# A change to a kernel

A Trainium2 kernel in raw Bass for eight cores. Each change is traced through the code before it is run; then its result is given, and at the end why.

## The inputs

From the reference program:

~~~python
D_MODEL = 1024
BATCH = 8
SEQ = 2048
DEPTH = 1
DEC_BATCH = 128
DEC_SEQ = 1
PAST_LEN = 16384
PAGE_SIZE = 128
LRU_WIDTH = 768
N_LRU_BLOCKS = 6
LRU_BLOCK = LRU_WIDTH // N_LRU_BLOCKS
LRU_CONV = 4
LRU_C = 8.0
SC_WIDTH = 768
SC_GROUPS = 6
SC_CONV = 3
N_MEM = 256
XA_HEADS = 4
XA_HEAD_DIM = 128
XA_WIDTH = XA_HEADS * XA_HEAD_DIM
N_BRANCH = 3
EPS = 1e-6
IN_COLS = 2 * LRU_WIDTH + 4 * SC_WIDTH + 2 * XA_WIDTH + N_BRANCH * D_MODEL
SPLIT_POINTS = (
    LRU_WIDTH,
    2 * LRU_WIDTH,
    2 * LRU_WIDTH + SC_WIDTH,
    2 * LRU_WIDTH + 2 * SC_WIDTH,
    2 * LRU_WIDTH + 3 * SC_WIDTH,
    2 * LRU_WIDTH + 4 * SC_WIDTH,
    2 * LRU_WIDTH + 4 * SC_WIDTH + XA_WIDTH,
    2 * LRU_WIDTH + 4 * SC_WIDTH + 2 * XA_WIDTH,
)
kernel_name = "hawk_shortconv_memxattn_step"
def setup_inputs(seed: int = 0) -> dict:
    key = jax.random.key(seed)
    ks = jax.random.split(key, 32)
    f32 = jnp.float32
    nrm = lambda k, shape, s: (jax.random.normal(k, shape, f32) * s)
    x_prompt = nrm(ks[0], (BATCH, SEQ, D_MODEL), 1.0)
    x_sample = nrm(ks[1], (DEC_BATCH, DEC_SEQ, D_MODEL), 1.0)
    cache_mem_k = nrm(ks[2], (DEPTH, DEC_BATCH, N_MEM, XA_HEADS, XA_HEAD_DIM), 1.0)
    cache_mem_v = nrm(ks[3], (DEPTH, DEC_BATCH, N_MEM, XA_HEADS, XA_HEAD_DIM), 1.0)
    state_lru_h = nrm(ks[4], (DEPTH, DEC_BATCH, LRU_WIDTH), 0.5)
    state_lru_conv = nrm(ks[5], (DEPTH, DEC_BATCH, LRU_CONV - 1, LRU_WIDTH), 1.0)
    state_sconv = nrm(ks[6], (DEPTH, DEC_BATCH, SC_CONV - 1, SC_WIDTH), 1.0)
    mem_prompt = nrm(ks[7], (BATCH, N_MEM, D_MODEL), 1.0)
    norm_g = 1.0 + nrm(ks[8], (DEPTH, D_MODEL), 0.02)
    mem_norm_g = 1.0 + nrm(ks[9], (DEPTH, D_MODEL), 0.02)
    w_in = nrm(ks[10], (DEPTH, D_MODEL, IN_COLS), D_MODEL ** -0.5)
    lru_conv_w = nrm(ks[11], (DEPTH, LRU_CONV, LRU_WIDTH), LRU_CONV ** -0.5)
    lru_conv_b = nrm(ks[12], (DEPTH, LRU_WIDTH), 0.01)
    lru_wa = nrm(ks[13], (DEPTH, N_LRU_BLOCKS, LRU_BLOCK, LRU_BLOCK), LRU_BLOCK ** -0.5)
    lru_ba = nrm(ks[14], (DEPTH, LRU_WIDTH), 0.01)
    lru_wx = nrm(ks[15], (DEPTH, N_LRU_BLOCKS, LRU_BLOCK, LRU_BLOCK), LRU_BLOCK ** -0.5)
    lru_bx = nrm(ks[16], (DEPTH, LRU_WIDTH), 0.01)
    a_c = jax.random.uniform(ks[17], (DEPTH, LRU_WIDTH), f32, 0.9, 0.999)
    a0 = a_c ** (1.0 / LRU_C)
    lru_lambda = jnp.log(a0) - jnp.log1p(-a0)
    lru_wo = nrm(ks[18], (DEPTH, LRU_WIDTH, D_MODEL), LRU_WIDTH ** -0.5)
    sconv_w = nrm(ks[19], (DEPTH, SC_CONV, SC_WIDTH), SC_CONV ** -0.5)
    sconv_wo = nrm(ks[20], (DEPTH, SC_WIDTH, D_MODEL), SC_WIDTH ** -0.5)
    xa_wk = nrm(ks[21], (DEPTH, D_MODEL, XA_WIDTH), D_MODEL ** -0.5)
    xa_wv = nrm(ks[22], (DEPTH, D_MODEL, XA_WIDTH), D_MODEL ** -0.5)
    xa_wo = nrm(ks[23], (DEPTH, XA_WIDTH, D_MODEL), XA_WIDTH ** -0.5)
    w_out = nrm(ks[24], (DEPTH, D_MODEL, D_MODEL), D_MODEL ** -0.5)
    final_norm_g = 1.0 + nrm(ks[25], (D_MODEL,), 0.02)
    return {
        "x_prompt": x_prompt, "x_sample": x_sample,
        "cache_mem_k": cache_mem_k, "cache_mem_v": cache_mem_v,
        "state_lru_h": state_lru_h, "state_lru_conv": state_lru_conv,
        "state_sconv": state_sconv, "mem_prompt": mem_prompt,
        "norm_g": norm_g, "mem_norm_g": mem_norm_g, "w_in": w_in,
        "lru_conv_w": lru_conv_w, "lru_conv_b": lru_conv_b,
        "lru_wa": lru_wa, "lru_ba": lru_ba, "lru_wx": lru_wx, "lru_bx": lru_bx,
        "lru_lambda": lru_lambda, "lru_wo": lru_wo,
        "sconv_w": sconv_w, "sconv_wo": sconv_wo,
        "xa_wk": xa_wk, "xa_wv": xa_wv, "xa_wo": xa_wo,
        "w_out": w_out, "final_norm_g": final_norm_g,
    }
~~~

## The kernel

This version passes the check below. Parts that the changes do not touch are left out, as marked.

~~~python
import itertools
import math
from contextlib import ExitStack
import numpy as np
import concourse.bass as bass
import concourse.mybir as mybir
from concourse.bass_utils import run_bass_kernel_spmd
F32 = mybir.dt.float32
BF16 = mybir.dt.bfloat16
AF = mybir.ActivationFunctionType
ALU = mybir.AluOpType
AX = mybir.AxisListType
NCORES = 8
T = 2048
TS = 16
TT = T + TS
D = 1024
KC = 8
W = 768
NCH = 6
NM = 256
XW = 512
IN_COLS = 8704
EPS = 1e-6
SCALE = 1.0 / math.sqrt(128.0)
C_LX, C_LG, C_SB, C_SCG, C_SH, C_SG, C_Q, C_QG, C_MG = 0, 768, 1536, 2304, 3072, 3840, 4608, 5120, 5632
JORD = (1, 5, 0, 2, 3, 4, 6, 7)
EXTRA = (("g", 0), ("g", 1), ("q", 2), ("g", 2), ("q", 3), ("g", 3))
def weight_plan():
    def blk(c):
        return ("in", c)
# ... lines 32 to 36 left out
    for n in range(NCH):
        plan.append((f"A{n}", [blk(C_LX + n * 128), blk(C_LG + n * 128)]))
        plan.append((f"G{n}", [blk(C_SG + n * 128), extra[n]]))
        plan.append((f"B{n}", [blk(C_SCG + n * 128), blk(C_SH + n * 128)]))
    for j in JORD:
        plan.append((f"Mg{j}", [blk(C_MG + x * 1024 + j * 128) for x in range(3)]))
        plan.append((f"Mo{j}", [("lwo", j), ("swo", j), ("xwo", j)]))
    plan.append(("xo0", [("xwo", j) for j in range(4)]))
    plan.append(("xo1", [("xwo", j) for j in range(4, 8)]))
    return plan
PIECE = {"in": (8, 128), "lwo": (6, 128), "swo": (6, 128), "xwo": (4, 128)}
WPLAN = weight_plan()
WL_N = sum(128 * PIECE[kind][0] * PIECE[kind][1] for _, ps in WPLAN for kind, _ in ps)
NSLOT = 4
SLOT_E = 3072
class Tok:
    __slots__ = ("name", "w", "r", "over")
    def __init__(self, name="", over=()):
        self.name = name
        self.w = None
        self.r = {}
        self.over = list(over)
class Stream:
    def __init__(self, key, sem):
        self.key = key
        self.sem = sem
        self.cnt = 0
        self.seen = {}
        self.ops = []
        self.pending = False
class Sched:
    def __init__(self, nc):
        self.nc = nc
        self.sems = {}
        self.streams = {}
        self.dma_cnt = {}
    def add_stream(self, key, sem):
        self.sems[key] = sem
        self.streams[key] = Stream(key, sem)
    def add_dma_sem(self, key, sem):
        self.sems[key] = sem
        self.dma_cnt[key] = 0
    def _needs(self, st, reads, writes):
        needs = {}
        def need(ev):
            if ev is None:
                return
            k, v = ev
            if needs.get(k, 0) < v:
                needs[k] = v
# ... lines 87 to 116 left out
        def run(eng, waits=waits, fn=fn, inc=inc):
            for k, v in waits:
                eng.wait_ge(sems[k], v)
            ins = fn(eng)
            if inc:
                ins.then_inc(sem, 1)
# ... lines 123 to 129 left out
    def dma(self, key, semkey, out, in_, reads=(), writes=(), nowait=False, after=(), **kw):
        st = self.streams[key]
        waits = [] if nowait else self._needs(st, list(reads) + list(after), writes)
        self.dma_cnt[semkey] += 16
        ev = (semkey, self.dma_cnt[semkey])
        sems = self.sems
        def run(eng, waits=waits):
            for k, v in waits:
                eng.wait_ge(sems[k], v)
            eng.dma_start(out=out, in_=in_, **kw).then_inc(sems[semkey], 16)
        st.ops.append(run)
        for t in writes:
            t.w = ev
            t.r = {}
        for t in reads:
            if t.r.get(semkey, 0) < ev[1]:
                t.r[semkey] = ev[1]
    def wait_dma(self, keys, semkey):
        v = self.dma_cnt[semkey]
        sems = self.sems
        for k in keys:
            st = self.streams[k]
            if v and st.seen.get(semkey, 0) < v:
                st.seen[semkey] = v
                st.ops.append(lambda eng, v=v: eng.wait_ge(sems[semkey], v))
# ... lines 155 to 172 left out
            def run(eng, waits=waits):
                for kk, v in waits:
                    eng.wait_ge(sems[kk], v)
# ... lines 176 to 180 left out
        def mk(key):
            def body(eng):
                for o in ss[key].ops:
                    o(eng)
            return body
# ... lines 186 to 190 left out
def build_program():
    nc = bass.Bass("TRN2", target_bir_lowering=False)
    def din(name, shape):
        return nc.dram_tensor(name, shape, F32, kind="ExternalInput").ap()
    def dout(name, shape):
        return nc.dram_tensor(name, shape, F32, kind="ExternalOutput").ap()
# ... lines 197 to 210 left out
    qsd = nc.dram_tensor("qsd", [TS, XW], BF16, kind="Internal").ap()
# ... lines 212 to 219 left out
    with es:
        def sb(name, shape, dt):
            return es.enter_context(nc.sbuf_tensor(name, shape, dt))
# ... lines 223 to 236 left out
        SIT = SIT_t[:].rearrange("p (n s b) -> p n s b", n=NCH, s=8)
# ... lines 238 to 240 left out
        SO = SO_t[:].rearrange("p (a b) -> p a b", a=NCH)
# ... lines 242 to 244 left out
        RW = 26120
        R = sb("R", [128, RW], F32)
        def carve(off_b, nelem, dt):
            assert off_b % 4 == 0
            if dt == F32:
                assert off_b // 4 + nelem <= RW, (off_b, nelem)
                return R[:, off_b // 4: off_b // 4 + nelem]
            assert nelem % 2 == 0 and off_b // 4 + nelem // 2 <= RW, (off_b, nelem)
            return R[:, off_b // 4: off_b // 4 + nelem // 2].bitcast(BF16)
        SLOT_B = SLOT_E * 2
        Z0 = NSLOT * SLOT_B
        O_WAB = Z0
        O_LXP = O_WAB + 3072
        O_XC = O_LXP + 8208
        O_SCG = O_XC + 8192
        O_CINP = O_SCG + 4096
        O_THR = O_CINP + 8208
        O_THI = O_THR + 8192
        O_A2 = O_THI + 8192
        O_KT = O_A2 + 8192
        O_VB = O_KT + 2048
        O_QT = O_VB + 2048
        O_PTE = O_QT + 8192
        O_RD = O_PTE + 4096
        O_QS = O_RD + 4096
        O_SQG = O_QS + 1024
        assert O_SQG + 2048 <= RW * 4
        PP = [es.enter_context(nc.psum_tensor(f"PP{i}", [128, 1024], F32)) for i in range(3)]
        PQ = es.enter_context(nc.psum_tensor("PQ", [128, 1024], F32))
        PS, PX = PQ[:, 0:512], PQ[:, 512:1024]
# ... lines 275 to 278 left out
        S = Sched(nc)
        for k in ["pe", "act", "dve", "pool", "sp"]:
            S.add_stream(k, es.enter_context(nc.semaphore("s_" + k)))
        NXB = 9
        NXR = 16
        dsem_names = (["cst", "wab", "wkv", "out", "wo", "fg", "prm", "kv0", "kv1"] + [f"x{i}" for i in range(NXB)] + [f"k{i}" for i in range(2)] + ["qb0", "qb1", "qsd"]
                      + [f"v{i}" for i in range(6)] + [f"ws{i}" for i in range(NSLOT)] + [f"fl{i}" for i in range(NXR)]
                      + [f"yo{i}" for i in range(5)] + [f"xq{i}" for i in range(1, NXB)])
        for k in dsem_names:
            S.add_dma_sem(k, es.enter_context(nc.semaphore("d_" + k)))
        block = es.enter_context(nc.Block())
        state = {"pp": 0}
        def next_pp():
            i = state["pp"] % 3
            state["pp"] += 1
            return PP[i], tPP[i]
        slots = [carve(i * SLOT_B, SLOT_E, BF16) for i in range(NSLOT)]
        tslot = [Tok(f"slot{i}") for i in range(NSLOT)]
        wtiles, WT = [], {}
        w_off = 0
        for name, ps in WPLAN:
# ... lines 300 to 304 left out
            assert e_off <= SLOT_E, e_off
            WT[name] = len(wtiles)
            wtiles.append((w_off, e_off, lst))
            w_off += 128 * e_off
        wstate = {"issued": 0, "cap": WT["B5"]}
        def w_issue_upto(i, after=()):
            while wstate["issued"] <= min(i, wstate["cap"], len(wtiles) - 1):
                j = wstate["issued"]
                sl = j % NSLOT
                off, width, _ = wtiles[j]
                src = wl[off:off + 128 * width].rearrange("(p e) -> p e", p=128)
                S.dma("pool", f"ws{sl}", slots[sl][:, 0:width], src, writes=[tslot[sl]], after=after)
                wstate["issued"] += 1
        def w_get(name):
            i = WT[name]
            assert wstate["issued"] > i, name
            sl = i % NSLOT
            views = []
            for (off, kc, ncols) in wtiles[i][2]:
                v = slots[sl][:, off:off + kc * ncols].rearrange("p (k c) -> p k c", k=kc)
                views.append([v[:, k, :] for k in range(kc)])
            return views, tslot[sl]
        def mm_group(out_ap, pairs, reads, wtok, last_inc=True):
            n = len(pairs)
            for i, (l, r) in enumerate(pairs):
                S.op("pe", lambda e, l=l, r=r, i=i: e.matmul(out_ap, l, r, start=(i == 0), stop=(i == n - 1)),
                     reads=reads, writes=[wtok], inc=(last_inc and i == n - 1))
        HALF = 1024
# ... lines 333 to 335 left out
        NT = len(tiles)
        t_uTi = [Tok(f"uT{i}") for i in range(17)]
        t_uTh = [Tok("uTh0"), Tok("uTh1")]
        def u_toks(lo, hi):
            if lo >= T:
                return [t_uTi[16]]
            return t_uTi[lo // 128: hi // 128]
        def unit(lhs, arr, lo, reads):
            pp, tk = next_pp()
            for b in range(2):
                pairs = [(lhs[k], arr[:, k, lo + b * 512: lo + (b + 1) * 512]) for k in range(len(lhs))]
                mm_group(pp[:, b * 512:(b + 1) * 512], pairs, reads, tk, last_inc=(b == 1))
            return pp, tk
        def uunit(lhs, h, wtk):
            return unit(lhs, uT, h * HALF, [wtk] + u_toks(h * HALF, (h + 1) * HALF))
        def samp_mm(out_ap, lhs, wtk, bank_tok, inc=True):
            mm_group(out_ap, [(lhs[k], uT[:, k, T:TT]) for k in range(KC)], [wtk, t_uTi[16]], bank_tok, last_inc=inc)
# ... lines 353 to 374 left out
        def x_load(ti, after=(), queue="sp"):
            src, nr, kind, c0 = tiles[ti]
            S.dma(queue, f"x{ti % NXB}" if queue == "sp" else f"xq{ti}", xbuf[ti % NXB][0:nr, :], src, writes=[t_x[ti % NXB]], after=after)
        def n_sq(ti):
            src, nr, kind, c0 = tiles[ti]
            xb_, tx = xbuf[ti % NXB], t_x[ti % NXB]
            S.op("act", lambda e, xb_=xb_, nr=nr, ti=ti: e.activation(out=junk[0:nr, :], in_=xb_[0:nr, :], func=AF.Square,
                                                                      accum_out=stat[0:nr, ti:ti + 1]),
                 reads=[tx, t_stat], writes=[t_st0[ti], t_junk])
            S.op("act", lambda e, nr=nr, ti=ti: e.activation(out=stat[0:nr, ti:ti + 1], in_=stat[0:nr, ti:ti + 1], func=AF.Sqrt,
                                                             scale=1.0 / D, bias=epst[0:nr, 0:1]),
                 reads=[t_st0[ti], t_eps], writes=[t_st0[ti]])
        def n_scale(ti):
            src, nr, kind, c0 = tiles[ti]
            xb_, tx = xbuf[ti % NXB], t_x[ti % NXB]
            xn_, txn = xnb[ti % 4], t_xn[ti % 4]
            S.op("dve", lambda e, nr=nr, ti=ti: e.reciprocal(out=stat[0:nr, ti:ti + 1], in_=stat[0:nr, ti:ti + 1]),
                 reads=[t_st0[ti]], writes=[t_st0[ti]])
            S.op("dve", lambda e, xb_=xb_, xn_=xn_, nr=nr, ti=ti: e.tensor_scalar(out=xn_[0:nr, :], in0=xb_[0:nr, :],
                                                                                scalar1=stat[0:nr, ti:ti + 1], scalar2=None,
                                                                                op0=ALU.mult),
                 reads=[tx, t_st0[ti]], writes=[txn])
        def n_tr(ti):
            src, nr, kind, c0 = tiles[ti]
            xn_, txn = xnb[ti % 4], t_xn[ti % 4]
            bankb, tbank = (PXb, tPX) if ti % 2 == 0 else (PSb, tPS)
            for kc in range(KC):
                S.op("pe", lambda e, xn_=xn_, nr=nr, kc=kc, bankb=bankb: e.transpose(bankb[:, kc * 128: kc * 128 + nr],
                                                                                    xn_[0:nr, kc * 128:(kc + 1) * 128],
                                                                                    identb[0:nr, 0:nr]),
                     reads=[txn, t_identb], writes=[tbank], inc=(kc == KC - 1))
        def n_copy(ti):
            src, nr, kind, c0 = tiles[ti]
            bankb, tbank = (PXb, tPX) if ti % 2 == 0 else (PSb, tPS)
            pview = bankb.rearrange("p (k t) -> p k t", k=KC)[:, :, 0:nr]
            dst = (uT if kind == "u" else mnT)[:, :, c0:c0 + nr]
            gcols = pT[:, 0:8] if kind == "u" else pT[:, 8:16]
            tdst = t_uTi[ti] if kind == "u" else t_mnT
            S.op("dve", lambda e, dst=dst, pview=pview, gcols=gcols, nr=nr: e.tensor_tensor(
                out=dst, in0=pview, in1=gcols.unsqueeze(2).to_broadcast([128, KC, nr]), op=ALU.mult),
                reads=[tbank, t_pT], writes=[tdst])
# ... lines 416 to 429 left out
        x_load(1, queue="pool")
# ... lines 431 to 440 left out
        x_load(8, queue="pool")
        S.op("act", lambda e: e.activation(out=stat2[:, 0:1], in_=epst[:], func=AF.Sqrt), reads=[t_eps, t_sm], writes=[t_sm])
        def dv_derive():
            S.op("act", lambda e: e.activation(out=dv[:, 0:6], in_=pT[:, 58:64], func=AF.Exp, scale=-1.0),
                 reads=[t_pT], writes=[t_dv])
            S.op("act", lambda e: e.activation(out=dv[:, 6:12], in_=dv[:, 0:6], func=AF.Ln, bias=1.0, scale=1.0),
                 reads=[t_dv], writes=[t_dv])
            S.op("dve", lambda e: e.tensor_scalar(out=dv[:, 0:6], in0=dv[:, 6:12], scalar1=-4.0, scalar2=None, op0=ALU.mult),
                 reads=[t_dv], writes=[t_dv])
            S.op("dve", lambda e: e.tensor_scalar(out=dv[:, 6:12], in0=dv[:, 6:12], scalar1=-8.0, scalar2=None, op0=ALU.mult),
                 reads=[t_dv], writes=[t_dv])
            S.op("dve", lambda e: e.tensor_scalar(out=dv[:, 12:24], in0=pT[:, 46:58], scalar1=0.5, scalar2=None, op0=ALU.mult),
                 reads=[t_pT, t_dv], writes=[t_dv])
# ... lines 454 to 457 left out
        def start_unit(name, i0, cnt_):
            views, wtk = w_get(name)
            pp, tk = next_pp()
            su_pp[name, i0] = (pp, tk)
            c0, c1 = i0 * 128, (i0 + cnt_) * 128
            for b in range(2):
                pairs = [(views[b][k], uT[:, k, c0:c1]) for k in range(KC)]
                mm_group(pp[:, b * 512:b * 512 + c1 - c0], pairs, [wtk] + u_toks(c0, c1), tk, last_inc=(b == 1))
        def start_copy(name, i0, cnt_):
# ... lines 467 to 470 left out
            if name == "q0":
                S.op("act", lambda e: e.copy(out=qT[:, :, c0:c1], in_=src), reads=[tk], writes=[t_qT[0][g], t_qT[1][g]])
            elif name != "sb23":
                n0 = int(name[2])
                S.op("act", lambda e: e.copy(out=gB[:, n0:n0 + 2, c0:c1], in_=src), reads=[tk],
                     writes=[t_gB[n0][g // 2], t_gB[n0 + 1][g // 2]])
            else:
                S.op("dve", lambda e: e.tensor_copy(gB[:, 2:4, c0:c1], src), reads=[tk],
                     writes=[t_gB[2][g // 2], t_gB[3][g // 2]])
        def w_done(name):
            w_issue_upto(WT[name] + NSLOT)
        t_awake = tPP[2]
        def awake(cnt):
            for i in range(cnt):
                S.op("pe", lambda e: e.matmul(PP[2][:, 0:128], onesb[:], onesb[:], start=True, stop=True),
                     reads=[t_ones], writes=[t_awake], inc=(i == cnt - 1))
        SU = ("q0", "sb01", "sb23", "sb45")
        START = (
# ... lines 489 to 495 left out
        for step in START.split():
            what = step[0]
            ti, *u_ = [int(v) for v in step[1:].split(".")]
            if what == "q":
                n_sq(ti)
            elif what == "c":
                n_scale(ti)
            elif what == "e":
                n_copy(ti)
            elif what == "a":
                awake(ti)
            elif what == "u":
                start_unit(SU[ti], *u_)
            elif what == "k":
                start_copy(SU[ti], *u_)
            else:
# ... lines 512 to 518 left out
                if ti == 18:
# ... lines 520 to 524 left out
                    S.op("act", lambda e, pps=pps: e.copy(out=qs_tok[0:TS, 0:256], in_=pps[0:TS, 0:256]), reads=[tks],
                         writes=[t_qs])
                    w_done("q0")
        for i_, nm in enumerate(SU[1:]):
            v_, tk_ = w_get(nm)
# ... lines 530 to 533 left out
        for nm in SU[1:]:
            w_done(nm)
        dv_derive()
        kb = xnb[0].rearrange("p (k t) -> p k t", k=2)
# ... lines 538 to 564 left out
        def gate_unit(lhs, wtk, c, h):
            pp, tk = uunit(lhs, h, wtk)
            S.op("act", lambda e: e.activation(out=og[:, c, h * HALF:(h + 1) * HALF], in_=pp[:], func=AF.Silu),
                 reads=[tk], writes=[t_og[c][2 * h], t_og[c][2 * h + 1]])
# ... lines 569 to 579 left out
        t_xcb = [Tok("xcb0"), Tok("xcb1")]
        t_sil = [Tok("sil0"), Tok("sil1")]
        t_thr = [Tok("thr0", over=[t_x[0]]), Tok("thr1", over=[t_x[1]])]
        t_thi = [Tok("thi0", over=[t_x[2]]), Tok("thi1", over=[t_x[3]])]
# ... lines 584 to 594 left out
        def att_s1(i):
            h, g = att[i]
            pe_, tpe = pTe[i % 2], t_pTe[i % 2]
            pp, tk = next_pp()
            for mc in range(2):
                mm_group(pp[:, mc * 512:(mc + 1) * 512],
                         [(kT[:, h, mc * 128:(mc + 1) * 128], qT[:, h % 2, g * 512:(g + 1) * 512])],
                         [t_kT, t_qT[h % 2][g]], tk, last_inc=(mc == 1))
            S.op("act", lambda e: e.activation(out=pe_, in_=pp[:].rearrange("p (k t) -> p k t", k=2), func=AF.Exp, scale=SCALE),
                 reads=[tk], writes=[tpe])
        def att_s2(i):
            h, g = att[i]
            pe_, tpe = pTe[i % 2], t_pTe[i % 2]
            rd, trd = rden[i % 2], t_rden[i % 2]
            mm_group(PS[:, :], [(vb[:, mc, h * 128:(h + 1) * 128], pe_[:, mc, :]) for mc in range(2)], [t_vb, tpe], tPS)
            mm_group(PX[:, :], [(onesb[:], pe_[:, mc, :]) for mc in range(2)], [t_ones, tpe], tPX)
            S.op("act", lambda e: e.activation(out=rd, in_=PX[:, :], func=AF.Ln), reads=[tPX], writes=[trd])
            S.op("act", lambda e: e.activation(out=rd, in_=rd, func=AF.Exp, scale=-1.0), reads=[trd], writes=[trd])
        def att_s3(i):
            h, g = att[i]
            c0 = g * 512
            rd, trd = rden[i % 2], t_rden[i % 2]
            S.op("dve", lambda e: e.tensor_tensor(out=rd, in0=PS[:, :], in1=rd, op=ALU.mult), reads=[tPS, trd], writes=[trd])
            S.op("dve", lambda e: e.tensor_tensor(out=og[:, h, c0:c0 + 512], in0=rd, in1=og[:, h, c0:c0 + 512], op=ALU.mult),
                 reads=[trd, t_og[h][g]], writes=[t_og[h][g]])
        att_q = {0: [0, 1], 1: [2, 3, 4], 2: [5, 6, 7], 3: [8, 9], 4: [10, 11], 5: [12, 13, 14, 15]}
        def lx_unit(n, h, lhs, wtk):
            lo = h * HALF
            pp, tk = uunit(lhs, h, wtk)
            S.op("act", lambda e: e.copy(out=lxp[:, 3 + lo:3 + lo + HALF], in_=pp[:]), reads=[tk], writes=[t_lxp[h]])
            S.op("act", lambda e: e.activation(out=xc[:, lo:lo + HALF], in_=lxp[:, lo:lo + HALF], func=AF.Identity,
                                               scale=pT[:, 16 + n:17 + n], bias=pT[:, 40 + n:41 + n]),
                 reads=t_lxp[0:h + 1] + [t_pT], writes=[t_xc[h]])
        def conv4(n, h):
            lo = h * HALF
            for k in range(1, 4):
                S.op("dve", lambda e, k=k: e.scalar_tensor_tensor(out=xc[:, lo:lo + HALF], in0=lxp[:, lo + k:lo + k + HALF],
                                                                  scalar=pT[:, 16 + k * 6 + n:17 + k * 6 + n],
                                                                  in1=xc[:, lo:lo + HALF], op0=ALU.mult, op1=ALU.add),
                     reads=t_lxp[0:h + 1] + [t_xc[h]], writes=[t_xc[h]])
            if h == 1:
                S.op("pool", lambda e: e.tensor_copy(SO[:, n, 0:3], lxp[:, T:T + 3]), reads=[t_lxp[1]], writes=[t_SO])
        def cast_xc(n, h):
            lo = h * HALF
            S.op("act", lambda e: e.copy(out=xcb[h], in_=xc[:, lo:lo + HALF]), reads=[t_xc[h]], writes=[t_xcb[h]])
# ... lines 640 to 653 left out
        def decay(n, h):
            sl = slice(h * HALF, (h + 1) * HALF)
            S.op("act", lambda e: e.activation(out=a2b[:, sl], in_=thr[:, sl], func=AF.Exp, scale=dv[:, 6 + n:7 + n],
                                               bias=dv[:, 6 + n:7 + n]),
                 reads=[t_thr[h], t_dv], writes=[t_a2[h]])
            S.op("act", lambda e: e.activation(out=thr[:, sl], in_=thr[:, sl], func=AF.Exp, scale=dv[:, n:n + 1],
                                               bias=dv[:, n:n + 1]),
                 reads=[t_thr[h], t_dv], writes=[t_thr[h]])
            S.op("dve", lambda e: e.tensor_scalar(out=a2b[:, sl], in0=a2b[:, sl], scalar1=1.0, scalar2=-1.0, op0=ALU.min,
                                                  op1=ALU.mult),
                 reads=[t_a2[h]], writes=[t_a2[h]])
        def root(n, h):
            sl = slice(h * HALF, (h + 1) * HALF)
            S.op("act", lambda e: e.activation(out=a2b[:, sl], in_=a2b[:, sl], func=AF.Sqrt, bias=1.0, scale=1.0),
                 reads=[t_a2[h]], writes=[t_a2[h]])
        def gated(n, h):
            sl = slice(h * HALF, (h + 1) * HALF)
            S.op("dve", lambda e: e.scalar_tensor_tensor(out=thi[:, sl], in0=thi[:, sl], scalar=1.0, in1=xc[:, sl],
                                                         op0=ALU.add, op1=ALU.mult),
                 reads=[t_thi[h], t_xc[h]], writes=[t_thi[h]])
        def tail_A(n, h):
            sl = slice(h * HALF, (h + 1) * HALF)
            lo = h * HALF
            S.op("dve", lambda e: e.scalar_tensor_tensor(out=thi[:, sl], in0=a2b[:, sl], scalar=0.5, in1=thi[:, sl],
                                                         op0=ALU.mult, op1=ALU.mult),
                 reads=[t_a2[h], t_thi[h]], writes=[t_thi[h]])
            init = 0.0 if h == 0 else a2b[:, lo - 1:lo]
            S.op("dve", lambda e: e.tensor_tensor_scan(out=a2b[:, sl], data0=thr[:, sl], data1=thi[:, sl], initial=init,
                                                       op0=ALU.mult, op1=ALU.add),
                 reads=[t_thr[h], t_thi[h]] + ([t_a2[0]] if h else []), writes=[t_a2[h]])
            S.op("dve", lambda e: e.tensor_tensor(out=gA[:, n, sl], in0=a2b[:, sl], in1=gA[:, n, sl], op=ALU.mult),
                 reads=[t_a2[h], t_gA[n][h]], writes=[t_gA[n][h]])
            if h == 1:
                S.op("pool", lambda e: e.tensor_copy(SO[:, n, 3:4], a2b[:, T - 1:T]), reads=[t_a2[1]], writes=[t_SO])
        def sc_unit(n, h, lhs, wtk):
            lo = h * HALF
            pp, tk = uunit(lhs, h, wtk)
            S.op("act", lambda e: e.copy(out=cinp[:, 2 + lo:2 + lo + HALF], in_=pp[:]), reads=[tk], writes=[t_cinp[h]])
        sh_pp = {}
        def sh_unit(n, h, lhs, wtk):
            sh_pp[h] = uunit(lhs, h, wtk)
        def sh_prod(n, h):
            lo = h * HALF
            pp, tk = sh_pp[h]
            S.op("dve", lambda e: e.tensor_tensor(out=cinp[:, 2 + lo:2 + lo + HALF], in0=pp[:], in1=cinp[:, 2 + lo:2 + lo + HALF],
                                                  op=ALU.mult),
                 reads=[tk, t_cinp[h]], writes=[t_cinp[h]])
        def sh_taps(n, h):
            lo = h * HALF
            S.op("dve", lambda e: e.tensor_scalar(out=cy, in0=cinp[:, lo:lo + HALF], scalar1=pT[:, 64 + n:65 + n], scalar2=None,
                                                  op0=ALU.mult),
                 reads=t_cinp[0:h + 1] + [t_pT], writes=[t_cy])
            for k in range(1, 3):
                S.op("dve", lambda e, k=k: e.scalar_tensor_tensor(out=cy, in0=cinp[:, lo + k:lo + k + HALF],
                                                                  scalar=pT[:, 64 + k * 6 + n:65 + k * 6 + n], in1=cy,
                                                                  op0=ALU.mult, op1=ALU.add),
                     reads=t_cinp[0:h + 1] + [t_cy], writes=[t_cy])
        def sh_out(n, h):
            lo = h * HALF
            S.op("dve", lambda e: e.tensor_tensor(out=cy, in0=cy, in1=sil[h], op=ALU.mult), reads=[t_cy, t_sil[h]],
                 writes=[t_cy])
            S.op("dve", lambda e: e.tensor_tensor(out=gB[:, n, lo:lo + HALF], in0=cy, in1=gB[:, n, lo:lo + HALF], op=ALU.mult),
                 reads=[t_cy, t_gB[n][h]], writes=[t_gB[n][h]])
            if h == 1:
                S.op("pool", lambda e: e.tensor_copy(SO[:, n, 4:6], cinp[:, T:T + 2]), reads=[t_cinp[1]], writes=[t_SO])
        def lg_unit(n, h, lhs, wtk):
            lo = h * HALF
            pp, tk = uunit(lhs, h, wtk)
            S.op("act", lambda e: e.activation(out=gA[:, n, lo:lo + HALF], in_=pp[:], func=AF.Silu), reads=[tk],
                 writes=[t_gA[n][h]])
        def sg_unit(n, h, lhs, wtk):
            pp, tk = uunit(lhs, h, wtk)
            S.op("act", lambda e: e.activation(out=sil[h], in_=pp[:], func=AF.Silu), reads=[tk], writes=[t_sil[h]])
        def q_unit(c, h, lhs, wtk):
            lo = h * HALF
            pp, tk = uunit(lhs, h, wtk)
            S.op("act", lambda e: e.copy(out=qT[:, c % 2, lo:lo + HALF], in_=pp[:]), reads=[tk],
                 writes=[t_qT[c % 2][2 * h], t_qT[c % 2][2 * h + 1]])
        for n in range(NCH):
# ... lines 733 to 736 left out
            conv4(n, 1)
            if n:
                tail_A(n - 1, 0)
                tail_A(n - 1, 1)
            lg_unit(n, 0, vlg, ta)
            lg_unit(n, 1, vlg, ta)
            cast_xc(n, 0)
            cast_xc(n, 1)
            vsx, tg = w_get(f"G{n}")
            sg_unit(n, 0, vsx[0], tg)
            gates(n, 0)
            gated(n, 0)
            sg_unit(n, 1, vsx[0], tg)
            xk, xc_ = EXTRA[n]
            def extra(h):
                if xk == "g":
                    gate_unit(vsx[1], tg, xc_, h)
                else:
                    q_unit(xc_, h, vsx[1], tg)
            extra(0)
            gates(n, 1)
            gated(n, 1)
            extra(1)
            samp_mm(PS[:, 0:TS], vlx, ta, tPS, inc=False)
            samp_mm(PS[:, TS:2 * TS], vlg, ta, tPS, inc=False)
            samp_mm(PS[:, 2 * TS:3 * TS], vsx[0], tg, tPS)
            if xk == "g":
                samp_mm(PX[:, 0:TS], vsx[1], tg, tPX)
            else:
                mm_group(PX[0:TS, 0:128], [(uT[:, k, T:TT], vsx[1][k]) for k in range(KC)], [tg, t_uTi[16]], tPX)
            S.op("act", lambda e, n=n: e.copy(out=samp[:, n, 0:3, :], in_=PS[:, 0:3 * TS].rearrange("p (s b) -> p s b", s=3)),
                 reads=[tPS], writes=[t_samp[n]])
            if xk == "g":
                S.op("act", lambda e, xc_=xc_: e.activation(out=sqg[:, xc_, :], in_=PX[:, 0:TS], func=AF.Silu), reads=[tPX],
                     writes=[t_sqg])
            else:
                S.op("act", lambda e, xc_=xc_: e.copy(out=qs_tok[0:TS, xc_ * 128:(xc_ + 1) * 128], in_=PX[0:TS, 0:128]),
                     reads=[tPX], writes=[t_qs])
            if n == NCH - 1:
                wstate["cap"] = WT[f"Mo{JORD[0]}"]
                tslot[WT[f"Mg{JORD[0]}"] % NSLOT].over = [t_xcb[1]]
                w_done(f"A{n}")
            else:
                w_done(f"A{n}")
                w_done(f"G{n}")
            (vsc, vsh), tb = w_get(f"B{n}")
            aq = list(att_q[n])
            four = len(aq) == 4
            att_s1(aq[0])
            decay(n, 0)
            sc_unit(n, 0, vsc, tb)
            att_s2(aq[0])
            if four:
                att_s1(aq[1])
            sh_unit(n, 0, vsh, tb)
            att_s3(aq[0])
            sh_prod(n, 0)
            if four:
                att_s2(aq[1])
                att_s3(aq[1])
            sh_taps(n, 0)
            rest = aq[2:] if four else aq[1:]
            att_s1(rest[0])
            decay(n, 1)
            sc_unit(n, 1, vsc, tb)
            att_s2(rest[0])
            att_s3(rest[0])
            sh_out(n, 0)
            if len(rest) > 1:
                att_s1(rest[1])
            sh_unit(n, 1, vsh, tb)
            sh_prod(n, 1)
            if len(rest) > 1:
                att_s2(rest[1])
                att_s3(rest[1])
            sh_taps(n, 1)
            sh_out(n, 1)
            root(n, 0)
            root(n, 1)
            ppb, tkb = next_pp()
            samp_mm(ppb[:, 0:TS], vsc, tb, tkb, inc=False)
            samp_mm(ppb[:, TS:2 * TS], vsh, tb, tkb)
            S.op("act", lambda e, n=n, ppb=ppb: e.copy(out=samp[:, n, 3:5, :],
                                                       in_=ppb[:, 0:2 * TS].rearrange("p (s b) -> p s b", s=2)),
                 reads=[tkb], writes=[t_samp[n]])
            if n < NCH - 1:
                w_done(f"B{n}")
        wstate["cap"] = len(wtiles)
        tslot[WT[f"Mg{JORD[1]}"] % NSLOT].over = [t_sil[1]]
        w_done("G5")
        w_done("B5")
        O_ST = O_XC
        st_tmp4 = carve(O_ST, NCH * 4 * TS, F32).rearrange("p (n k b) -> p n k b", n=NCH, k=4)
        off_ = O_ST + NCH * 4 * TS * 4
        def st_buf(mult_=1, dt=F32):
            nonlocal_off[0] += NCH * TS * mult_ * 4
            return carve(nonlocal_off[0] - NCH * TS * mult_ * 4, NCH * TS * mult_, dt)
        nonlocal_off = [off_]
        s_xc = st_buf()
        s_xcb = carve(nonlocal_off[0], NCH * TS, BF16)
        nonlocal_off[0] += NCH * TS * 2
        s_th = st_buf(2)
        s_e = st_buf(2)
        s_a = st_buf(2)
        s_h = st_buf()
        s_sl = st_buf(2)
        s_cy = st_buf()
        t_s4 = Tok("s4", over=t_xc)
        t_sxc, t_sth, t_se, t_sa, t_sh, t_ssl, t_scy = (Tok(x_, over=t_xc) for x_ in ("sxc", "sth", "se", "sa", "sh", "ssl", "scy"))
        def nb(ap):
            return ap.rearrange("p (n b) -> p n b", n=NCH)
        def bc(ap, cnt):
            return ap.unsqueeze(2).to_broadcast([128, cnt, TS])
        def gen_ab():
            rs = t_samp
            S.op("act", lambda e: e.activation(out=s_sl.rearrange("p (n s b) -> p n s b", n=NCH, s=2), in_=samp[:, :, 1:3, :],
                                               func=AF.Silu), reads=rs, writes=[t_ssl])
            S.op("dve", lambda e: e.tensor_copy(SIT[:, :, 3, :], samp[:, :, 0, :]), reads=rs, writes=[t_SIT])
            S.op("dve", lambda e: e.tensor_tensor(out=SIT[:, :, 6, :], in0=samp[:, :, 3, :], in1=samp[:, :, 4, :], op=ALU.mult),
                 reads=rs, writes=[t_SIT])
            for k in range(4):
                S.op("dve", lambda e, k=k: e.tensor_tensor(out=st_tmp4[:, :, k, :], in0=SIT[:, :, k, :],
                                                           in1=bc(pT[:, 16 + k * 6:22 + k * 6], NCH), op=ALU.mult),
                     reads=[t_SIT, t_pT], writes=[t_s4])
            S.op("dve", lambda e: e.tensor_reduce(out=nb(s_xc), in_=st_tmp4.rearrange("p n k b -> p n b k"), axis=AX.X, op=ALU.add),
                 reads=[t_s4], writes=[t_sxc])
            S.op("dve", lambda e: e.tensor_tensor(out=nb(s_xc), in0=nb(s_xc), in1=bc(pT[:, 40:46], NCH), op=ALU.add),
                 reads=[t_sxc, t_pT], writes=[t_sxc])
            S.op("dve", lambda e: e.tensor_copy(s_xcb, s_xc), reads=[t_sxc], writes=[t_sxc])
            yield
            for gi in range(2):
                for n in range(NCH):
                    c_ = (gi * NCH + n) * TS
                    S.op("pe", lambda e, gi=gi, n=n, c_=c_: e.matmul(PS[:, c_:c_ + TS], wab[:, gi, n, :],
                                                                    s_xcb[:, n * TS:(n + 1) * TS], start=True, stop=True),
                         reads=[t_wab, t_sxc], writes=[tPS], inc=(gi == 1 and n == NCH - 1))
            v12 = lambda ap: ap.rearrange("p (g b) -> p g b", g=12)
            S.op("dve", lambda e: e.scalar_tensor_tensor(out=v12(s_th), in0=v12(PS[:, 0:12 * TS]), scalar=0.5,
                                                         in1=bc(dv[:, 12:24], 12), op0=ALU.mult, op1=ALU.add),
                 reads=[tPS, t_dv], writes=[t_sth])
            S.op("act", lambda e: e.activation(out=s_th, in_=s_th, func=AF.Tanh), reads=[t_sth], writes=[t_sth])
            yield
            r_, i_ = nb(s_th[:, 0:96]), nb(s_th[:, 96:192])
            S.op("dve", lambda e: e.scalar_tensor_tensor(out=nb(s_e[:, 0:96]), in0=r_, scalar=1.0, in1=bc(dv[:, 6:12], NCH),
                                                         op0=ALU.add, op1=ALU.mult), reads=[t_sth, t_dv], writes=[t_se])
            S.op("dve", lambda e: e.scalar_tensor_tensor(out=nb(s_e[:, 96:192]), in0=r_, scalar=1.0, in1=bc(dv[:, 0:6], NCH),
                                                         op0=ALU.add, op1=ALU.mult), reads=[t_sth, t_dv], writes=[t_se])
            S.op("act", lambda e: e.activation(out=s_a, in_=s_e, func=AF.Exp), reads=[t_se], writes=[t_sa])
            S.op("dve", lambda e: e.tensor_scalar(out=s_a[:, 0:96], in0=s_a[:, 0:96], scalar1=1.0, scalar2=-1.0, op0=ALU.min,
                                                  op1=ALU.mult), reads=[t_sa], writes=[t_sa])
            S.op("act", lambda e: e.activation(out=s_e[:, 0:96], in_=s_a[:, 0:96], func=AF.Sqrt, bias=1.0, scale=1.0),
                 reads=[t_sa], writes=[t_se])
            yield
            S.op("dve", lambda e: e.scalar_tensor_tensor(out=s_e[:, 0:96], in0=s_e[:, 0:96], scalar=0.5, in1=s_xc, op0=ALU.mult,
                                                         op1=ALU.mult), reads=[t_se, t_sxc], writes=[t_se])
            S.op("dve", lambda e: e.scalar_tensor_tensor(out=s_e[:, 0:96], in0=s_th[:, 96:192], scalar=1.0, in1=s_e[:, 0:96],
                                                         op0=ALU.add, op1=ALU.mult), reads=[t_se, t_sth], writes=[t_se])
            S.op("dve", lambda e: e.tensor_tensor(out=nb(s_h), in0=nb(s_a[:, 96:192]), in1=SIT[:, :, 7, :], op=ALU.mult),
                 reads=[t_sa, t_SIT], writes=[t_sh])
            S.op("dve", lambda e: e.tensor_tensor(out=s_h, in0=s_h, in1=s_e[:, 0:96], op=ALU.add), reads=[t_sh, t_se],
                 writes=[t_sh])
            sl4 = s_sl.rearrange("p (n s b) -> p n s b", n=NCH, s=2)
            S.op("dve", lambda e: e.tensor_tensor(out=gA[:, :, T:TT], in0=nb(s_h), in1=sl4[:, :, 0, :], op=ALU.mult),
                 reads=[t_sh, t_ssl], writes=[t_gA[n][2] for n in range(NCH)])
            yield
            for k in range(3):
# ... lines 903 to 917 left out
        O_WO = O_THI
        O_FG = O_CINP + 8208 + 1248
        Kb = [carve(O_WO + i * 4096, 1024, F32).rearrange("p (c f) -> p c f", c=2) for i in range(2)]
        PT = carve(O_WO + 8192, 2 * 64, BF16).rearrange("p (c x) -> p c x", c=2)
# ... lines 922 to 925 left out
        NVB = 6
# ... lines 927 to 935 left out
        def k_load(b):
            S.dma("sp", f"k{b % 2}", Kb[b % 2], ck[b].rearrange("(m c) f -> m c f", c=2), writes=[t_Kb[b % 2]])
        def v_load(b):
            S.dma("pool", f"v{b % NVB}", Vb[b % NVB], cv[b].rearrange("(m c) f -> m c f", c=2), writes=[t_Vb[b % NVB]])
        def q_load(b):
            S.dma("sp", f"qb{b % 2}", qb[b % 2], qsd[b].partition_broadcast(128), reads=[t_qsd], writes=[t_qb[b % 2]])
# ... lines 942 to 1000 left out
        for j in range(KC):
            a_, b_ = Z0 + j * TT * 2, Z0 + (j + 1) * TT * 2
            dead_j = [t for (u0, u1, ts_) in lay if u0 < b_ and a_ < u1 for t in ts_]
            t_mT.append([Tok(f"mT{j}{r}", over=dead_j) for r in range(3)])
        wo = carve(O_WO, KC * D, BF16).rearrange("p (k c) -> p k c", k=KC)
        t_wo = Tok("wo", over=t_Kb + t_Vb + [t_PT, t_Sall, t_E, t_P])
        dead_c = [t_kT, t_vb] + t_qT[0] + t_qT[1] + t_pTe + t_rden
        NTH = 3
        thb = [carve(O_KT + i * 4096, 1024, F32) for i in range(NTH)]
        tacc = [carve(O_KT + 12288 + i * 4096, 1024, F32) for i in range(2)]
        t_th = [Tok(f"th{i}", over=dead_c) for i in range(NTH)]
        t_acc = [Tok(f"acc{i}", over=dead_c) for i in range(2)]
        fgb = carve(O_FG, 1024, F32)
        t_fgb = Tok("fgb", over=t_thr)
        ths = carve(O_FG + 4096, 8 * 48, F32).rearrange("p (j x) -> p j x", j=8)
        accs = carve(O_FG + 4096 + 1536, 8 * TS, F32).rearrange("p (j b) -> p j b", j=8)
        tzs = carve(O_FG + 4096 + 1536 + 512, 2 * TS, F32)
        t_ths, t_accs, t_tzs = Tok("ths", over=t_thr), Tok("accs", over=t_thr), Tok("tzs", over=t_thr)
        assert O_FG + 4096 + 1536 + 512 + 128 <= O_WO
        t_arr = {"u0": Tok("du0"), "u1": Tok("du1"), "b0": Tok("db0"), "b1": Tok("db1")}
        gsrc = [(gA, NCH), (gB, NCH), (og, 4)]
        xorder = [2, 1, 0]
        cnt = {"t": 0}
        def g_toks(x, h):
            if x == 2:
                return [t_og[c][2 * h + q_] for c in range(4) for q_ in range(2)]
            return [(t_gA if x == 0 else t_gB)[n][h] for n in range(NCH)]
        def merge_x(j, h, xi, vg, tg, vo, to):
            lo, hi = h * HALF, (h + 1) * HALF
            acc, tacc_ = tacc[h], t_acc[h]
            x = xorder[xi]
            garr, nk = gsrc[x]
            th_, tth = thb[cnt["t"] % NTH], t_th[cnt["t"] % NTH]
            cnt["t"] += 1
            pp, tk = unit(vg[x], uT, lo, [tg, t_arr[f"u{h}"]] + u_toks(lo, hi))
            S.op("act", lambda e, pp=pp, th_=th_: e.activation(out=th_, in_=pp[:], func=AF.Tanh, scale=0.5),
                 reads=[tk], writes=[tth])
            zp_, tkz = unit(vo[x], garr, lo, [to, t_arr[f"b{h}"]] + g_toks(x, h))
            zp = zp_[:]
            if xi == 0:
                S.op("dve", lambda e, th_=th_, zp=zp: e.scalar_tensor_tensor(out=acc, in0=th_, scalar=1.0, in1=zp,
                                                                             op0=ALU.add, op1=ALU.mult),
                     reads=[tth, tkz], writes=[tacc_])
                return
            S.op("dve", lambda e, th_=th_, zp=zp: e.scalar_tensor_tensor(out=th_, in0=th_, scalar=1.0, in1=zp,
                                                                        op0=ALU.add, op1=ALU.mult),
                 reads=[tth, tkz], writes=[tth])
            if xi == 1:
                S.op("pool", lambda e, th_=th_: e.tensor_tensor(out=acc, in0=acc, in1=th_, op=ALU.add),
                     reads=[tth, tacc_], writes=[tacc_])
            else:
                S.op("pool", lambda e, th_=th_: e.tensor_tensor(out=mT[:, j, lo:hi], in0=acc, in1=th_, op=ALU.add),
                     reads=[tth, tacc_], writes=[t_mT[j][h]])
        def merge_sample(j, vg, tg, vo, to):
            for x in range(3):
                samp_mm(PS[:, x * TS:(x + 1) * TS], vg[x], tg, tPS, inc=False)
            for x in range(2):
                mm_group(PS[:, (3 + x) * TS:(4 + x) * TS], [(vo[x][k], gsrc[x][0][:, k, T:TT]) for k in range(NCH)],
                         [to] + [(t_gA if x == 0 else t_gB)[n][2] for n in range(NCH)], tPS, last_inc=(x == 1))
            S.op("act", lambda e: e.activation(out=ths[:, j, :], in_=PS[:, 0:3 * TS], func=AF.Tanh, scale=0.5),
                 reads=[tPS], writes=[t_ths])
            S.op("dve", lambda e: e.scalar_tensor_tensor(out=tzs, in0=ths[:, j, 0:2 * TS], scalar=1.0, in1=PS[:, 3 * TS:5 * TS],
                                                         op0=ALU.add, op1=ALU.mult), reads=[tPS, t_ths], writes=[t_tzs])
            S.op("dve", lambda e: e.tensor_tensor(out=accs[:, j, :], in0=tzs[:, 0:TS], in1=tzs[:, TS:2 * TS], op=ALU.add),
                 reads=[t_tzs], writes=[t_accs])
        sgen = itertools.chain(gen_ab(), gen_sample())
        late = []
        for j in JORD:
            vg, tg = w_get(f"Mg{j}")
            vo, to = w_get(f"Mo{j}")
            w_ = (vg, tg, vo, to)
            if j == JORD[0]:
                for xi in range(3):
                    for h in range(2):
                        merge_x(j, h, xi, *w_)
                        if xi == 0:
                            tail_A(NCH - 1, h)
                        if (xi, h) == (0, 1):
                            k_load(0)
                            k_load(1)
                            S.dma("sp", "qsd", qsd[:, :], qs_tok[0:TS, :], reads=[t_qs], writes=[t_qsd])
                            q_load(0)
                            q_load(1)
                        if (xi, h) in ((1, 1), (2, 1)):
                            next(sgen, None)
                late.append((j, w_))
            else:
                for h in range(2):
                    for xi in range(3):
                        merge_x(j, h, xi, *w_)
                        next(sgen, None)
                        if late and (h, xi) == (1, 0):
                            j0, w0 = late.pop()
                            merge_sample(j0, *w0)
                            w_done(f"Mg{j0}")
                            w_done(f"Mo{j0}")
                merge_sample(j, *w_)
            if j == 3:
                S.dma("sp", "fg", fgb, final_norm_g.partition_broadcast(128), writes=[t_fgb])
            if j not in (JORD[0], JORD[-1]):
                w_done(f"Mg{j}")
                w_done(f"Mo{j}")
        for _ in sgen:
            pass
        xr, t_xr = [], []
        for h in range(2):
            for arr_t, nk, key in ((uT_t, 8, "u"), (gA_t, 6, "b"), (gB_t, 6, "b"), (og_t, 4, "b")):
                if h == 1 and key != "u":
                    continue
                a32 = arr_t[:].bitcast(F32).rearrange("p (k t) -> p k t", k=nk)
                for i in range(nk // 2):
                    xr.append(a32[:, 2 * i:2 * i + 2, h * 512:(h + 1) * 512])
                    t_xr.append(Tok(f"xr{len(xr)}", over=[t_arr[f"{key}{h}"]]))
        assert len(xr) == NXR
        yr = [carve(O_KT + i * 4096, 1024, F32) for i in range(4)]
        t_yr = [Tok(f"yr{i}", over=t_th + t_acc) for i in range(4)]
        ftiles = [(xp[i * 128:(i + 1) * 128, :], y_p[i * 128:(i + 1) * 128, :], 128, i * 128) for i in range(16)]
        ftiles.insert(8, (xs[:, :], y_s[:, :], TS, T))
        NF = len(ftiles)
        t_stF = [Tok(f"stF{i}") for i in range(NF)]
        def f_load(ti):
            src, dst, nr, c0 = ftiles[ti]
            S.dma("sp", f"fl{ti % NXR}", xr[ti % NXR][0:nr], src.rearrange("p (a c) -> p a c", a=2), writes=[t_xr[ti % NXR]])
        def f_mm(ti):
            src, dst, nr, c0 = ftiles[ti]
            xr_, txr = xr[ti % NXR], t_xr[ti % NXR]
            yr_, tyr = yr[ti % 4], t_yr[ti % 4]
            r = 2 if c0 >= T else c0 // HALF
            pp, tk = next_pp()
            for b in range(2):
                pairs = [(mT[:, k, c0:c0 + nr], wo[:, k, b * 512:(b + 1) * 512]) for k in range(KC)]
                mm_group(pp[0:nr, b * 512:(b + 1) * 512], pairs, [t_mT[k][r] for k in range(KC)] + [t_wo], tk, last_inc=(b == 1))
            S.op("dve", lambda e: e.scalar_tensor_tensor(
                out=yr_[0:nr, :].rearrange("p (a c) -> p a c", a=2), in0=pp[0:nr, :].rearrange("p (a c) -> p a c", a=2),
                scalar=0.5, in1=xr_[0:nr], op0=ALU.mult, op1=ALU.add),
                reads=[tk, txr], writes=[tyr])
        ycs = carve(O_FG + 4096, 8 * TS, F32).rearrange("p (j b) -> p j b", j=8)
        t_ycs = Tok("ycs", over=[t_ths])
        def s_mm():
            pp, tk = next_pp()
            for j in range(8):
                mm_group(pp[:, j * TS:(j + 1) * TS], [(wo[:, k, j * 128:(j + 1) * 128], mT[:, k, T:TT]) for k in range(KC)],
                         [t_mT[k][2] for k in range(KC)] + [t_wo], tk, last_inc=(j == 7))
            S.op("act", lambda e: e.copy(out=ycs, in_=pp[:, 0:8 * TS].rearrange("p (j b) -> p j b", j=8)), reads=[tk],
                 writes=[t_ycs])
        def s_tr(ti):
            xr_, txr = xr[ti % NXR], t_xr[ti % NXR]
            yr_, tyr = yr[ti % 4], t_yr[ti % 4]
            pp, tk = next_pp()
            for j in range(8):
                S.op("pe", lambda e, j=j: e.transpose(pp[0:TS, j * 128:(j + 1) * 128], ycs[:, j, :], ident[:, :]),
                     reads=[t_ycs, t_ident], writes=[tk], inc=(j == 7))
            S.op("dve", lambda e: e.scalar_tensor_tensor(
                out=yr_[0:TS, :].rearrange("p (a c) -> p a c", a=2), in0=pp[0:TS, :].rearrange("p (a c) -> p a c", a=2),
                scalar=0.5, in1=xr_[0:TS], op0=ALU.mult, op1=ALU.add),
                reads=[tk, txr], writes=[tyr])
# ... lines 1157 to 1183 left out
        def f_sq(ti):
            src, dst, nr, c0 = ftiles[ti]
            xr_, txr = xr[ti % NXR], t_xr[ti % NXR]
            yr_, tyr = yr[ti % 4], t_yr[ti % 4]
            col = 32 + ti
            S.op("act", lambda e: e.activation(out=xr_[0:nr], in_=yr_[0:nr, :].rearrange("p (a c) -> p a c", a=2), func=AF.Square,
                                               accum_out=stat2[0:nr, col:col + 1]),
                 reads=[tyr, t_sm], writes=[txr, t_stF[ti]])
            S.op("act", lambda e: e.activation(out=stat2[0:nr, col:col + 1], in_=stat2[0:nr, col:col + 1], func=AF.Sqrt,
                                               scale=1.0 / D, bias=epst[0:nr, 0:1]),
                 reads=[t_stF[ti], t_eps], writes=[t_stF[ti]])
        def f_out(ti):
            src, dst, nr, c0 = ftiles[ti]
            yr_, tyr = yr[ti % 4], t_yr[ti % 4]
            col = 32 + ti
            S.op("dve", lambda e: e.reciprocal(out=stat2[0:nr, col:col + 1], in_=stat2[0:nr, col:col + 1]),
                 reads=[t_stF[ti]], writes=[t_stF[ti]])
            S.op("dve", lambda e: e.scalar_tensor_tensor(
                out=yr_[0:nr, :], in0=yr_[0:nr, :], scalar=stat2[0:nr, col:col + 1], in1=fgb[0:nr, :], op0=ALU.mult, op1=ALU.mult),
                reads=[tyr, t_stF[ti], t_fgb], writes=[tyr])
            S.dma("sp", f"yo{ti % 4}", dst, yr_[0:nr, :], reads=[tyr])
        def sample_out():
            for i_ in range(2):
                vxo, txo = w_get(f"xo{i_}")
                for jj in range(4):
                    j = 4 * i_ + jj
                    mm_group(PS[:, j * TS:(j + 1) * TS], [(vxo[jj][k], og[:, k, T:TT]) for k in range(4)],
                             [txo] + [t_og[c][4] for c in range(4)], tPS, last_inc=(j == 7))
            S.op("dve", lambda e: e.scalar_tensor_tensor(out=ths[:, :, 0:TS], in0=ths[:, :, 2 * TS:3 * TS], scalar=1.0,
                                                         in1=PS[:, 0:8 * TS].rearrange("p (j b) -> p j b", j=8), op0=ALU.add,
                                                         op1=ALU.mult), reads=[tPS, t_ths], writes=[t_ths])
            S.op("dve", lambda e: e.tensor_tensor(out=mT[:, :, T:TT], in0=ths[:, :, 0:TS], in1=accs, op=ALU.add),
                 reads=[t_ths, t_accs], writes=[t_mT[j][2] for j in range(8)])
# ... lines 1217 to 1238 left out
_CACHE = {}
def _get_program():
    if "nc" not in _CACHE:
        _CACHE["nc"] = build_program()
    return _CACHE["nc"]
# ... lines 1244 to 1303 left out
~~~

## The check

Each version is built for the chip and then run in the instruction-level simulator with its race detector on. The run must end, and the outputs must be finite and agree with the reference within bounds. A version can fail by a data race, a semaphore race, a deadlock, NaN or inf, wrong values, a read of memory that it has not written, or a refusal by the build. The simulator fills memory that was never written with NaN and refuses most reads of bytes that still belong to an earlier tile. The race detector takes semaphore waits and drains, with what follows from them, as order. Queue order serves between TensorE's matmuls and transposes, except in the row-tile case below; on another engine it does not order a compute instruction's write after an earlier compute instruction's read, whatever the distance. It also counts as data races, when nothing orders them, two engines on one PSUM bank and 32-partition quadrant, reads included; two matmuls from different row tiles of one tiling mode into one bank and quadrant; and two Pool instructions in which different Q7 cores both read or both write the same 16 partitions, the cores being counted from each operand's start partition. A wait on an engine's compute instruction covers its earlier compute instructions. Most reads of SBUF or PSUM bytes last written under another tensor's name are refused, padding included.

## Change 1, to the kernel above

~~~diff
--- before.py
+++ after.py
@@ -809,8 +809,9 @@
             if len(rest) > 1:
                 att_s2(rest[1])
                 att_s3(rest[1])
-            sh_taps(n, 1)
-            sh_out(n, 1)
+            if n < NCH - 1:
+                sh_taps(n, 1)
+                sh_out(n, 1)
             root(n, 0)
             root(n, 1)
             ppb, tkb = next_pp()
@@ -821,10 +822,6 @@
                  reads=[tkb], writes=[t_samp[n]])
             if n < NCH - 1:
                 w_done(f"B{n}")
-        wstate["cap"] = len(wtiles)
-        tslot[WT[f"Mg{JORD[1]}"] % NSLOT].over = [t_sil[1]]
-        w_done("G5")
-        w_done("B5")
         O_ST = O_XC
         st_tmp4 = carve(O_ST, NCH * 4 * TS, F32).rearrange("p (n k b) -> p n k b", n=NCH, k=4)
         off_ = O_ST + NCH * 4 * TS * 4
@@ -1073,7 +1070,15 @@
                 for xi in range(3):
                     for h in range(2):
                         merge_x(j, h, xi, *w_)
-                        if xi == 0:
+                        if (xi, h) == (0, 0):
+                            sh_taps(NCH - 1, 1)
+                        elif (xi, h) == (0, 1):
+                            sh_out(NCH - 1, 1)
+                            wstate["cap"] = len(wtiles)
+                            tslot[WT[f"Mg{JORD[1]}"] % NSLOT].over = [t_sil[1]]
+                            w_done("G5")
+                            w_done("B5")
+                        elif xi == 1:
                             tail_A(NCH - 1, h)
                         if (xi, h) == (0, 1):
                             k_load(0)
~~~

### Trace

1. Hunks in order.
 - Main loop: `sh_taps(n, 1)` and `sh_out(n, 1)` are skipped for n = 5. Touched: `cy`, `cinp`, `sil[1]`, `gB[:, 5, 1024:2048]`, `SO`.
 - After the loop: the cap raise, the `.over = [t_sil[1]]` and `w_done("G5")`, `w_done("B5")` are removed. Touched: weight slots, `ws*` semaphores.
 - Merge loop, j = 1: at (0,0) `sh_taps(5,1)` is added. At (0,1) `sh_out(5,1)`, the cap, the over list and the two `w_done` calls are added. `tail_A(5, h)` moves from xi == 0 to xi == 1. Touched: `thi`, `thr`, `a2b`, `gA[:, 5]`, `SO`. The `k_load`/`q_load` block at (0,1) stays in place.

2. Weight slots: are Mg1 and Mo1 issued before `w_get` at the top of the merge loop? At n = 5 the unchanged lines set `wstate["cap"] = WT["Mo1"]` and call `w_done("A5")`, which issues up to WT[A5] + 4. The plan gives A5, G5, B5, Mg1, Mo1, so A5 + 4 is Mo1. Both are issued, and the assert in `w_get` holds.

3. Are Mg5 and Mo5 issued in time? `w_done("G5")` reaches G5 + 4 = Mg5 and `w_done("B5")` reaches B5 + 4 = Mo5, both at (0,1) of j = 1. They are fetched by `w_get` only at j = 5. The cap is raised in the line before, so both issue.

4. Does the Mg5 load overwrite `sil[0]` before `sh_out(5,0)` reads it? An Mg tile has 3 × 8 × 128 = 3072 elements and fills its slot. The added lines call `sh_out(NCH - 1, 1)` first, which registers its read of `t_sil[1]`, later on DVE than the read of `sil[0]`, and only then set the over list and issue the load. The order of recording matches the old one, so this closes on the line order in the `elif (xi, h) == (0, 1)` branch.

5. Can the Pool queue jam? At (0,1) Pool now receives the `SO[:, 5, 4:6]` copy, then the Mg5 and Mo5 DMA starts, then the xi = 1 adds. The copy needs `sh_prod(5,1)`. The DMAs need matmuls of G5 and B5 and DVE's `sh_out`, all emitted earlier. No awaited event is emitted after its wait, so no cycle appears.

6. DVE neighbours and PSUM: `sh_taps` and `sh_out` use no PSUM, so the rotation of the three PP tiles is unaffected. `sh_pp[1]` was already consumed by `sh_prod(5,1)` in the loop.

7. Does a merge buffer overlap what the delayed `sh_*` operations use? `thb` and `tacc` cover O_KT through O_KT + 20480. That is KT 2048 + VB 2048 + QT 8192 + PTE 4096 + RD 4096, so they stop at O_QS. `cinp` has its own region O_CINP. The carve of `cy` is in left-out lines, and nothing is concluded from it. `mT[1]` occupies Z0 + 4128 to Z0 + 8256, inside the LXP region (Z0 + 3072 to Z0 + 11280), and is first written at xi = 2. The `cinp` region starts at Z0 + 3072 + 8208 + 8192 + 4096 = Z0 + 23568, which only `mT[5]` and later reach, at a later j.

8. Stage 1 of `gen_ab` starts at (1,1). Its scratch begins at O_XC and needs 1536 + 384 + 192 + 768 × 3 + 384 + 768 + 384 = 5952 bytes, inside the 8192 of `xc`. `tail_A` does not read `xc`, and `tail_A(5,1)` is emitted before that `next(sgen, None)`. This place is sound.

9. `tail_A` against the loads at (0,1). The printed lines are `O_WO = O_THI` and `Kb = [carve(O_WO + i * 4096, 1024, F32)... for i in range(2)]`. `Kb[0]` and `Kb[1]` therefore cover O_THI to O_THI + 8192, the whole space from O_THI to `O_A2 = O_THI + 8192`. That space is set aside for `thi`, 2048 columns of 4 bytes.

10. Old order by hand: (0,0) gives `tail_A(5,0)`. (0,1) gives `tail_A(5,1)`, then `k_load(0)`, `k_load(1)`. The last readers of `thi` are recorded before the loads compute their waits.

11. New order by hand:
 - (0,0): merge, `sh_taps(5,1)`.
 - (0,1): merge, `sh_out(5,1)`, weight loads, then `k_load(0)` and `k_load(1)` on SP.
 - (1,0): merge, then `tail_A(5,0)`, which reads and writes `thi[:, 0:1024]`.
 - (1,1): merge, then `tail_A(5,1)` on `thi[:, 1024:2048]`.

 The K loads now enter the record before the last two uses of `thi`.

12. Does anything order the two? `k_load` declares only `writes=[t_Kb[b % 2]]`. Whatever over list `t_Kb` carries (left out), it can name only events already recorded, the last on `t_thi` being `gated(5,0)` and `gated(5,1)`. So the DMA cannot wait for `tail_A`.

 In the other direction, `tail_A` declares `reads=[t_a2[h], t_thi[h]], writes=[t_thi[h]]`, and the scan adds `t_thr[h]`. `k_load` changes `t_Kb`, not `t_thi`, so these tokens carry no `k0` or `k1` event. `_needs` is left out. In the printed `Tok`, `over` is a list held by the later token only: `t_thi` is built over `t_x[2]` and `t_x[3]`, not over `t_Kb`.

13. Could an earlier DVE wait cover it by chance? Between the loads and `tail_A(5,0)`, DVE gets only the merge operation at (1,0), with tokens `tth` and `tkz`. Those stem from PE and ACT, which read weight slots, `uT`, `gB` and `og`. Nothing has read `Kb` yet, since `gen_sample` comes after `gen_ab` in the chain. No engine has waited on `k0` or `k1`. The Trainium skill on DMA says that the ordering an author has is the completion semaphore, and none stands here.

14. Consequence: the SP DMA into `Kb[0]` and DVE's `scalar_tensor_tensor` and scan on `thi[:, 0:1024]` touch the same bytes unordered, writes on both sides. `Kb[1]` does the same with the upper half. Values would also be damaged: either `thi` holds K data for the scan, or `tail_A` overwrites K after the load. Both carves lie in the tensor `R`, so no foreign-name read arises.

15. Remaining: `q_load` and the `qsd` store use `qs_tok`, `qsd` and `qb`. The place of `qb` is left out. The moved `tail_A` writes `gA[:, 5]` at xi = 1, while `xorder = [2, 1, 0]` reads `gA` only at xi = 2. `gB[:, 5]` is written by `sh_out` at (0,1), ahead of its reads at (1,1) for half 1. Both are in order.

16. Weighing: slot loads, Pool order, `gB` and `gA` uses all close. The K loads overtaking the last two uses of `thi` do not. The missing order is certain from the token lists and independent of timing, so a race report on `R` should come before any comparison of values. Wrong values are the second possibility.

Verdict before the run: it fails with a data race (chance of passing: 3 in 100).

### Result

The version failed with a data race.

~~~text
RaceCondition: Single-core race (core 0)
READ(R) without proper synchronization with prior op WRITE(R) that updates d_qb0 to 16, but this READ only waited on d_qb0 >= 0. The prior op is SDMA packets on HWDGE queue of SP (qSPDynamicHW) engines 0,1,2,3,4,5,6,7,8,9,10,11,12,13,14,15 (#19 on engine 0).
Prior Instruction I-7032 :  SP DMACopy out=[dt.bfloat16@R_set+36752:[[52240, 128], [1, 512]]] in=[dt.bfloat16@qsd_set:[[0, 128], [1, 512]]] queue=qSPDynamicHW mode=Copy oob_is_err=True cce_op=AluOpType.bypass single_packet=False ant_dge_precooked=True  update:S[d_qb0]+=16
Current Instruction I-6492 : DVE TensorScalarPtr out=[dt.float32@R_set+16136:[[26120, 128], [1, 1024]]] in=[dt.float32@R_set+18184:[[26120, 128], [1, 1024]], 0.5, dt.float32@R_set+16136:[[26120, 128], [1, 1024]]] op0=AluOpType.mult reverse0=False op1=AluOpType.mult reverse1=False apply_transpose=False is_tensor_scalar_addr=False is_scalar_tensor_tensor=True is_tensor_tensor_scan=False negate_second_output=False  update:S[s_dve]++1
~~~

## Trying a fix

Step 11 found the order; step 15 left `qb` open. I-7032 is `q_load(0)`: bf16 offset 36752 is byte 73504, `O_A2` + 768. I-6492 is `tail_A(5, 0)`, reading `a2b` from 18184 (byte 72736). The `elif xi == 1` line set it off; the loads must follow both tails.

~~~diff
--- before.py
+++ after.py
@@ -1081,5 +1081,5 @@
                         elif xi == 1:
                             tail_A(NCH - 1, h)
-                        if (xi, h) == (0, 1):
+                        if (xi, h) == (1, 1):
                             k_load(0)
                             k_load(1)
~~~

The K and q loads are now recorded after `tail_A(5, 1)` and before the first `next(sgen, None)`, so they meet the last uses of `thi` and `a2b` as in the passing order. The delayed taps stay delayed. Semaphore totals and space do not change, and `gen_sample` starts only after `gen_ab`. The remaining risk is a hidden clash of `cy` or another buffer whose carve is left out; that seems small. Chance of passing: 88 in 100.

The patched version passed the check.

The run confirms that with the block at (1,1) no race, wrong value or deadlock is left that the check reports; the patched version was not run on a chip. The patch cures the fault, and `sh_taps`, `sh_out` and both `tail_A` calls keep their new places. It gives up the chance for the K and q loads to run beside the (1,0) merge. The `qsd` store moves along, and no run tested it at (0,1) by itself. That the loads at (1,1) wait for both `tail_A` calls rests on the over lists of `t_Kb` and `t_qb` and on `_needs`, which are left out; the clean run agrees with it.

## Why change 1 failed

The deciding rule is that of a scheduler that records dependencies in program order: a DMA's waits are computed when it is recorded, so they cover only uses recorded before it. `tail_A` in turn declares `t_a2`, `t_thi`, `t_thr`, `t_gA` and `t_SO`, none of which a load marks. Before the change the block followed both `tail_A` calls at (0,1). A chip would likely be harmed (not run): the overview page of the Trainium skill calls unsynced concurrent access to the same memory a real hazard.

The trace in hindsight. The forecast was right. Steps 11 and 12 decided it: the loads stayed at (0,1) while `tail_A` moved to (1,0) and (1,1). The pair forecast was `Kb[0]` against `thi`; the pair reported was `qb[0]` against `a2b`, which step 15 had left open because the carve of `qb` is not printed. The `Kb` race is likely real but not shown by the message; the patched version moves those loads too. Step 12 rested partly on left-out lines (`_needs`, the list of `t_Kb`), so the word "certain" in step 16 was too strong; step 7 concluded nothing from the left-out carve of `cy`.

To carry over. When a computation is moved later in a kernel that records dependencies in program order, check every DMA or other operation that overwrites that computation's buffers: it must still be recorded after the last use, or another wait must hold it behind that use.
